# A change to a kernel

A Trainium2 kernel in raw Bass. Each change is traced through the code before it is run; then its result is given, and at the end why.

## The inputs

From the reference program:

~~~python
D_MODEL = 1024
BATCH = 1
SEQ = 128
DEPTH = 2
DEC_BATCH = 1
DEC_SEQ = 512
PAST_LEN = 128
GRID_W = 64
HEAD_DIM = 64
ATTN_WIDTH = D_MODEL // 2
ATTN_HEADS = ATTN_WIDTH // HEAD_DIM
ATTN_KV_HEADS = ATTN_HEADS // 4
ATTN_GROUP = ATTN_HEADS // ATTN_KV_HEADS
KV_WIDTH = ATTN_KV_HEADS * HEAD_DIM
HG_WIDTH = D_MODEL // 4
HG_DK = 64
HG_DV = 64
HG_HEADS = HG_WIDTH // HG_DK
FT_WIDTH = D_MODEL // 4
FT_CH = 64
FT_GROUPS = FT_WIDTH // FT_CH
MIX_WIDTH = ATTN_WIDTH + HG_WIDTH + FT_WIDTH
IN_WIDTH = ATTN_WIDTH + 2 * KV_WIDTH + 5 * HG_WIDTH + FT_WIDTH
IN_SPLITS = (
    ATTN_WIDTH,
    ATTN_WIDTH + KV_WIDTH,
    ATTN_WIDTH + 2 * KV_WIDTH,
    ATTN_WIDTH + 2 * KV_WIDTH + HG_WIDTH,
    ATTN_WIDTH + 2 * KV_WIDTH + 2 * HG_WIDTH,
    ATTN_WIDTH + 2 * KV_WIDTH + 3 * HG_WIDTH,
    ATTN_WIDTH + 2 * KV_WIDTH + 4 * HG_WIDTH,
    ATTN_WIDTH + 2 * KV_WIDTH + 5 * HG_WIDTH,
)
N_GROUPS = 4
EXPERTS_PER_GROUP = 4
N_EXPERTS = N_GROUPS * EXPERTS_PER_GROUP
~~~

The reference program's inputs, by name, type and shape:

~~~text
x_prompt: float32 [1, 128, 1024]
x_sample: float32 [1, 512, 1024]
cache_k: float32 [1, 2, 128, 2, 64]
cache_v: float32 [1, 2, 128, 2, 64]
state_fwd: float32 [1, 2, 4, 64, 64]
state_bwd: float32 [1, 2, 4, 64, 64]
c: float32 [1, 1024]
c_ctx: float32 [1024]
w_ada: float32 [2, 1024, 6144]
b_ada: float32 [2, 6144]
norm1_w: float32 [2, 1024]
norm2_w: float32 [2, 1024]
w_in: float32 [2, 1024, 2304]
q_norm_w: float32 [2, 64]
k_norm_w: float32 [2, 64]
hg_lb: float32 [2, 2, 256]
hg_norm_w: float32 [2, 64]
w_ft: float32 [2, 4, 64, 64]
w_out: float32 [2, 1024, 1024]
w_gr: float32 [2, 1024, 4]
b_gr: float32 [2, 4]
w_er: float32 [2, 1024, 16]
b_er: float32 [2, 16]
w_gate: float32 [2, 16, 1024, 256]
w_up: float32 [2, 16, 1024, 256]
w_down: float32 [2, 16, 256, 1024]
~~~

## The kernel

This version passes the check below. Parts that the changes do not touch are left out, as marked.

~~~python
from contextlib import ExitStack
import concourse.bass as bass
from concourse import mybir
ALU = mybir.AluOpType
ACT = mybir.ActivationFunctionType
AX_X = mybir.AxisListType.X
F32 = mybir.dt.float32
F32R = mybir.dt.float32r
I32 = mybir.dt.int32
U8 = mybir.dt.uint8
P = 128
D = 1024
KC = D // P
DEPTH = 2
NP, NS = 128, 512
TOK = NP + NS
TT = TOK // P
GROUPS = ((0, 0, NP), (1, NP, TOK))
HD = 64
CH = 64
NCH = TOK // CH
PROMPT_CH = NP // CH
HALVES = (32, 16, 8, 4, 2, 1)
NE, TOPK = 16, 2
NEG, EPG = 4, 4
DE = 256
MT = (TOPK * TOK + NE * (P - 1)) // P
SLOTS = MT * P
EPS = 1e-6
IN_W = 2304
BIG = 3.0e38
C_Q, C_K, C_HQ, C_HF, C_HG, C_FT = 0, 4, 5, 7, 11, 13
MIX = (0, 1, 2, 3, 11, 12, 13, 14)
RING = 5
ADA_HALF, IN_ITEMS, OUT_ITEMS = 12, 9, 4
IN_ORDER = (4, 5, 3, 7, 2, 0, 1, 8, 6)
def expert_items(l):
    s = []
    for i in range(MT + 1):
        s += [("gate", l, i), ("up", l, i)] if i < MT else []
        s += [("down", l, i - 1)] if i >= 1 else []
    return s
def weight_stream():
    s = []
    for l in range(DEPTH):
# ... lines 46 to 52 left out
        if l + 1 < DEPTH:
            s += [("ada", l + 1, ADA_HALF + i) for i in range(ADA_HALF)]
    return s
STREAM = weight_stream()
ITEM = {item: n for n, item in enumerate(STREAM)}
WB = 4
XB = 4
REST_BY = {("gate", 0): "dve", ("gate", 1): "pool", ("up", 0): "dve", ("up", 1): "dve", ("down", 0): "pool", ("down", 1): "dve"}
UNITS = [(k, l, j, h) for l in range(DEPTH) for k, _, j in expert_items(l) for h in range(2)]
UNIT = {u: n for n, u in enumerate(UNITS)}
REST_COUNT = {}
for _n, _u in enumerate(UNITS):
    REST_COUNT[_u] = 1 + sum(REST_BY[v[0], v[3]] == REST_BY[_u[0], _u[3]] for v in UNITS[:_n])
ADA_AT = (5, 7, 9, 10, 11, ADA_HALF)
PA_COND, PA_N1, PA_N2, PA_QN, PA_KN, PA_HN, PA_LB, PA_ROWS = 0, 16, 32, 48, 50, 52, 54, 62
PB0 = 64
NU = 8 * TT
N_PARAM_DMAS = 12
CONSTS = ("ident", "blockones", "ones", "rot", "tri", "dft64", "cosT", "sinT",
          "dft_s", "dft_p", "lvl", "restart", "tileno")
def shape_constants():
    import numpy as np
    c = {}
    c["ident"] = np.eye(P, dtype=np.float32)
    bo = np.zeros((P, P), np.float32)
    bo[:64, :64] = 1
    bo[64:, 64:] = 1
    c["blockones"] = bo
    c["ones"] = np.ones((P, P), np.float32)
    rot = np.zeros((P, P), np.float32)
    for m in range(P):
        if m % 32 < 16:
            rot[m + 16, m] = -1.0
        else:
            rot[m - 16, m] = 1.0
    c["rot"] = rot
    c["tri"] = np.triu(np.ones((P, P), np.float32), 1)
    k = np.arange(64)
    th = 2 * np.pi * ((k[:, None] * k[None, :]) % 64) / 64
    d64 = np.zeros((P, 2, P), np.float32)
    for b in range(2):
        d64[64 * b:64 * b + 64, 0, 64 * b:64 * b + 64] = np.cos(th)
        d64[64 * b:64 * b + 64, 1, 64 * b:64 * b + 64] = -np.sin(th)
    c["dft64"] = d64
    half = 32
    inv = (1.0 / (np.float32(10000.0) ** (np.arange(0, half, 2, dtype=np.float32) / np.float32(half)))).astype(np.float32)
    t = np.arange(NS)
    row, col = (t // 64).astype(np.float32), (t % 64).astype(np.float32)
    cosT, sinT = np.zeros((P, NS), np.float32), np.zeros((P, NS), np.float32)
    for p in range(P):
        d = p % 64
        ang = ((row if d < 32 else col) * inv[d % 16]).astype(np.float32)
        cosT[p], sinT[p] = np.cos(ang), np.sin(ang)
    c["cosT"], c["sinT"] = cosT, sinT
    def dft(n):
        i = np.arange(n)
        a = 2 * np.pi * ((i[:, None] * i[None, :]) % n) / n
        s = 1.0 / np.sqrt(n * 64.0)
        both = np.stack([np.cos(a) * s, np.sin(a) * s], 0)
        return both.reshape(2, n // P, P, n).transpose(2, 0, 1, 3).astype(np.float32).copy()
    c["dft_s"], c["dft_p"] = dft(NS), dft(NP)
    lvl = np.zeros((P, 2, len(HALVES), P), np.float32)
    s, q = np.arange(P)[:, None], np.arange(P)[None, :]
    for i, m in enumerate(HALVES):
        same = (s // (2 * m)) == (q // (2 * m))
        lvl[:, 0, i] = same & (s % (2 * m) < m) & (q % (2 * m) >= m)
        lvl[:, 1, i] = same & (s % (2 * m) >= m) & (q % (2 * m) < m)
    c["lvl"] = lvl
    c["restart"] = np.broadcast_to((np.arange(TOK) % CH != 0).astype(np.float32), (P, TOK)).copy()
    tn = np.zeros((P, 64), np.float32)
    tn[:, 0:MT] = np.arange(MT)
    tn[:, 32:36] = np.arange(4)
    tn[:, 40:40 + TT] = np.arange(TT)[None] * P + np.arange(P)[:, None]
    c["tileno"] = tn
    return c
def chunk_order(d):
    way = 1 if d == 0 else -1
    return list(range(PROMPT_CH))[::way] + list(range(PROMPT_CH, NCH))[::way]
def nth(l, n, i, ways=2):
    return l * ((n + ways - 1 - i % ways) // ways) + i // ways + 1
def all_of(eng, sems, l, n, each):
    for i in range(2):
        eng.wait_ge(sems[i], each * nth(l, n, n - 1 if (n - 1) % 2 == i else n - 2))
def _proj_unit(u):
    i, j = IN_ORDER[u // 2], u % 2
    def pair(ps):
        return ps[:, 1024 * (u % 2):1024 * (u % 2) + 1024]
    if (i, j) == (2, 1):
        return lambda pT, v, t, ps: (v[:, :, :], pair(ps)[:, 0:TOK].rearrange("p (t e) -> p t e", t=TT))
    if (i, j) == (6, 0):
        return lambda pT, v, t, ps: (t[:, 0:4, :], pair(ps).rearrange("p (t e) -> p t e", t=4))
    if (i, j) == (6, 1):
        return lambda pT, v, t, ps: (t[:, 4, :], pair(ps)[:, 0:256])
    c = 2 * i + j - (0 if i < 3 else 1 if i < 6 else 3)
    return lambda pT, v, t, ps: (pT[:, c, :], pair(ps)[:, 0:TOK])
PROJ_EVAC = [_proj_unit(u) for u in range(18)]
AFTER = {1: ("gate", 0), 2: ("gate", 1), 3: ("gate", 2), 4: ("gate", 3), 6: ("silu", 0), 7: ("silu", 1),
         8: ("silu", 2), 9: ("silu", 3), 10: ("qk", 0), 12: ("qk", 1), 13: ("qk", 2), 14: ("qk", 3), 15: ("qk", 4),
         16: ("qk", 5)}
QK_CHUNKS = (4, 0, 1, 2, 3)
GATE_CHUNKS = (5, 6, 11, 12)
PBUF = (4, 5, 8)
def build_program(nc, A, C, outs):
    y_prompt, y_sample, o_ck, o_cv, o_sf, o_sb = outs
    ctx = ExitStack()
    with ctx:
        def sb(name, shape, dt=F32):
            return ctx.enter_context(nc.sbuf_tensor(name, shape, dt))
        def sem(name):
            return ctx.enter_context(nc.semaphore(name))
        K = {n: sb("c_" + n, list(C[n].shape), U8 if n == "lvl" else F32) for n in CONSTS}
        ident, blockones, ones, rot, tri = (K[n] for n in ("ident", "blockones", "ones", "rot", "tri"))
# ... lines 165 to 167 left out
        hT_flat = hT[:, :, :].rearrange("p k t -> p (k t)")
# ... lines 169 to 172 left out
        i_tok = sb("i_tok", [P, TT, 256])
# ... lines 174 to 192 left out
        scr_at = nc.sbuf_base
        scr = sb("scr", [P, 12, TOK])
        scr_flat = scr[:, :, :].rearrange("p k t -> p (k t)")
        st = sb("st", [P, 3, 8])
        kout = scr[:, 11, 0:P]
        lgt = scr[0:NEG + NE, 5, :]
        rt = scr_flat[:, 6144:6844]
        slot_i = sb("slot_i", [P, TT, TOPK], I32)
        slot_tok = sb("slot_tok", [P, MT], I32)
        tile_e = sb("tile_e", [P, 32], I32)
        wgt = sb("wgt", [P, TT, TOPK])
        S = hT_flat[:, 0:9 * P].rearrange("p (n v) -> p n v", v=P)
        aT = hT_flat[:, 1280:2560].rearrange("p (n v) -> p n v", v=P)
        kz = hT_flat[:, 2560:2560 + 4 * TOK].rearrange("p (b h t) -> p b h t", b=2, h=2)
        lvl_f = pT_flat[:, 0:2 * len(HALVES) * P].rearrange("p (d i t) -> p d i t", d=2, t=P)
        rows = pT_flat[:, 2048:2304].rearrange("p (a b) -> p a b", a=2)
        ck_row = pT_flat[:, 2304:2304 + DEPTH * P].rearrange("p (l t) -> p l t", l=DEPTH)
        slot_row = i_tok[:, :, :].rearrange("p t e -> p (t e)").rearrange("p (i s) -> p i s", s=P)
        slot_tile = v_tok[:, :, :].rearrange("p t e -> p (t e)")[:, 0:TT * TOPK * MT].rearrange("p (i j) -> p i j", j=MT)
        xg = pT_flat[:, 0:XB * D].rearrange("p (b d) -> p b d", b=XB)
        sg = pT_flat[:, 4096:4608].rearrange("p (b f) -> p b f", b=2)
        hid = pT_flat[:, 4608:5120].rearrange("p (b f) -> p b f", b=2)
        yb = pT_flat[:, 5632:7680].rearrange("p (b d) -> p b d", b=2)
# ... lines 216 to 218 left out
        ps = ctx.enter_context(nc.psum_tensor("ps", [P, 8 * 512], F32))
# ... lines 220 to 223 left out
        def bank(b, n=512, off=0):
            return ps[:, b * 512 + off:b * 512 + off + n]
        h_dram = nc.dram_tensor("h_rows", (TOK, D), F32).ap()
        y_dram = nc.dram_tensor("y_rows", (SLOTS, D), F32).ap()
# ... lines 228 to 236 left out
        nsq = sem("nsq"); nsum = sem("nsum"); nrs = sem("nrs"); nscaled = sem("nscaled"); h_ok = sem("h_ok")
        proj_ps = sem("proj_ps"); proj_act = sem("proj_act"); proj_dve = sem("proj_dve")
        qsq = sem("qsq"); qsum = sem("qsum"); qrs = sem("qrs"); qnorm = sem("qnorm")
        qrot = sem("qrot"); qcos = sem("qcos"); qk_ok = sem("qk_ok")
        ck_ps = sem("ck_ps"); ck_sb = sem("ck_sb"); cache_out = sem("cache_out"); ko_sb = sem("ko_sb"); rt_e = sem("rt_e")
        sc_ps = sem("sc_ps"); sc_max = sem("sc_max"); sc_exp = sem("sc_exp"); sc_norm = sem("sc_norm")
        pt_ps = sem("pt_ps"); pt_sb = sem("pt_sb"); av_ps = sem("av_ps"); av_sb = sem("av_sb")
        sl_e = sem("sl_e"); sl_ok = sem("sl_ok")
        gt_in = sem("gt_in"); gt_e = sem("gt_e"); gt_den = sem("gt_den"); gt_ln = sem("gt_ln"); gt_ok = sem("gt_ok")
        dk_d = sem("dk_d"); dk_e = sem("dk_e"); dk_ok = sem("dk_ok")
        lv_d = sem("lv_d"); lv_e = sem("lv_e"); lv_ok = sem("lv_ok")
        g_ps = sem("g_ps"); kz_zero = sem("kz_zero"); dg_in = sem("dg_in"); g_used = sem("g_used"); s_ok = sem("s_ok")
        inter_ps = sem("inter_ps"); intra_ps = sem("intra_ps")
        on_sq = sem("on_sq"); on_sum = sem("on_sum"); on_rs = sem("on_rs"); on_ok = sem("on_ok")
        state_out = sem("state_out")
        f_ab = sem("f_ab"); f_abs = sem("f_abs"); f_z = sem("f_z"); f_zs = sem("f_zs"); f_o = sem("f_o"); f_os = sem("f_os")
        op_ps = sem("op_ps"); x_mid = sem("x_mid")
        lgt_ps = sem("lgt_ps"); lgt_sb = sem("lgt_sb"); lg_ps = sem("lg_ps"); lg_sb = sem("lg_sb"); rt_m = sem("rt_m"); rk_ps = sem("rk_ps"); rt_ok = sem("rt_ok")
        hr_ps = sem("hr_ps"); hr_sb = sem("hr_sb"); hr_out = [sem(f"hr_out{i}") for i in range(2)]
        tb_in = sem("tb_in"); tb_ps = sem("tb_ps"); tb_ok = sem("tb_ok")
        xg_in = [sem(f"xg_in{i}") for i in range(XB)]; xg_ps = sem("xg_ps"); xg_sb = sem("xg_sb")
# ... lines 258 to 263 left out
        N_CONST = len(CONSTS) - 1
        def item_dmas(n):
            kind, l, i = STREAM[n]
            return 4 if kind == "in" and IN_ORDER[i] < 2 else 3 if kind == "out" else 1
# ... lines 268 to 271 left out
        def free_slot(eng, n):
            kind, l, i = STREAM[n]
            if kind == "ada":
                eng.wait_ge(ada_ps, l * 2 * ADA_HALF + i + 1)
            elif kind == "in":
                eng.wait_ge(proj_ps, 2 * (l * IN_ITEMS + i + 1))
            elif kind == "out":
                eng.wait_ge(op_ps, 2 * (l * OUT_ITEMS + i + 1))
            else:
                for h in range(2):
                    eng.wait_ge(w_lo[REST_BY[kind, h]], REST_COUNT[kind, l, i, h])
        def multiplied(eng, kind, l, i):
            eng.wait_ge(w_used, UNIT[kind, l, i, 1] + 1)
        def unit_parts(kind, l, i, h):
            return slot(ITEM[kind, l, i])[:, 1024 * h:1024 * h + 1024], w_split[UNIT[kind, l, i, h] % WB]
        def rest(eng, engine, name, kind, l, i, h):
            src, dst = unit_parts(kind, l, i, h)
            eng.wait_ge(w_hi, UNIT[kind, l, i, h] + 1)
            engine.tensor_tensor(dst[:, 1, :], src, dst[:, 0, :], ALU.subtract).then_inc(w_lo[name], 1)
        def slot(n):
            return ring[:, n % RING, :]
        def x_whole(eng, l):
            if l == 0:
                eng.wait_ge(xt_act, 3)
                eng.wait_ge(xt_dve, 2)
            else:
                eng.wait_ge(x_new, KC * TT * l)
        block = ctx.enter_context(nc.Block())
        @block.sync
        def _(sp):
# ... lines 302 to 306 left out
            def next_item(n):
                if n >= RING:
                    free_slot(sp, n - RING)
                return slot(n), slot_in[n % RING]
            experts = [None, None]
            for n, (kind, l, i) in enumerate(STREAM):
# ... lines 313 to 316 left out
                elif kind == "in":
                    w_in = A["w_in"][l].rearrange("(k p) n -> p k n", p=P)
                    c0 = IN_ORDER[i]
                    if c0 < 2:
                        view = dst.rearrange("p (k c b j) -> p k c b j", k=KC, c=2, b=2)
                        for b in range(2):
                            for c in range(2):
                                at = 256 * b + 128 * c0 + 64 * c
                                sp.dma_start(view[:, :, c, b, :], w_in[:, :, at:at + 64]).then_inc(s, 16)
                    else:
                        sp.dma_start(cols, w_in[:, :, 256 * c0:256 * c0 + 256]).then_inc(s, 16)
# ... lines 328 to 349 left out
        def _(pool):
            steps = [0]
            def seq(ins):
                steps[0] += 1
                ins.then_inc(pool_step, 1)
                pool.wait_ge(pool_step, steps[0])
            nc.gpsimd.memset(wft[:], 0.0).then_inc(zero_done, 1)
            nc.gpsimd.memset(s_init[:], 0.0).then_inc(zero_done, 1)
            nc.gpsimd.memset(eps_t[:], EPS).then_inc(zero_done, 1)
            pool.wait_ge(zero_done, 3)
            for l in range(DEPTH):
# ... lines 361 to 368 left out
                pool.dma_start(br[0:1, l, NEG:], A["b_er"][l:l + 1]).then_inc(late_in, 16)
            pool.wait_ge(consts_in, 16 * N_CONST)
            for l in range(DEPTH):
                for i, c in enumerate(QK_CHUNKS):
                    n = l * 5 + i
                    pool.wait_ge(qnorm, n + 1)
                    if n >= 2:
                        pool.wait_ge(qk_ok, n - 1)
                    nc.gpsimd.tensor_tensor(scr[:, 2 + i % 2, 0:NS], pT[:, c, NP:], K["cosT"][:], ALU.mult).then_inc(qcos, 1)
                pool.wait_ge(proj_ps, 18 * (l + 1))
                nc.gpsimd.memset(hT_flat[:, 2560:], 0.0).then_inc(kz_zero, 1)
                for p in range(2):
                    for d in range(2):
                        u = (l * 2 + p) * 2 + d
                        if p == 0 and d == 0:
                            pool.wait_ge(gt_ok, 4 * l + 4)
                            pool.wait_ge(qk_ok, 5 * (l + 1))
                        b = pT[:, C_HF + 2 * d + p, :]
                        for i, m in enumerate(HALVES):
                            if i == 2:
                                if u % 4 == 0:
                                    pool.wait_ge(pt_ps, NU * (l + 1))
                                    pool.wait_ge(sl_ok, 4 * (l + 1))
                                if u >= 1:
                                    pool.wait_ge(g_ps, 9 * (u - 1) + 3)
                                nc.gpsimd.tensor_tensor(scr[:, 4, :], pT[:, C_HQ + p, :], decayed[:, 2 * d + p, :],
                                                        ALU.mult).then_inc(dg_in, 1)
                            n = u * 6 + i
                            if n >= 2:
                                pool.wait_ge(lv_ok, 3 * (n - 1))
                            bv = b.rearrange("p (n m) -> p n m", m=2 * m)
                            dv = scr[:, 2 + i % 2, :].rearrange("p (n m) -> p n m", m=2 * m)
                            nb = TOK // (2 * m)
                            if d == 0:
                                ref = bv[:, :, m - 1:m].to_broadcast([P, nb, m])
                                q, k = slice(m, 2 * m), slice(0, m)
                            else:
                                ref = bv[:, :, m:m + 1].to_broadcast([P, nb, m])
                                q, k = slice(0, m), slice(m, 2 * m)
                            nc.gpsimd.tensor_tensor(dv[:, :, q], bv[:, :, q], ref, ALU.subtract).then_inc(lv_d, 1)
                            nc.gpsimd.tensor_tensor(dv[:, :, k], ref, bv[:, :, k], ALU.subtract).then_inc(lv_d, 1)
                pool.wait_ge(tb_ok, l + 1)
                all_of(pool, hr_out, l, TT, 16)
                def gather(j):
                    if j >= XB:
                        pool.wait_ge(xg_ps, l * MT + j - XB + 1)
                    pool.indirect_dma_start(xg[:, j % XB, :], None, h_dram,
                                            bass.IndirectOffsetOnAxis(ap=slot_tok[:, j:j + 1], axis=0)).then_inc(xg_in[j % XB], 16)
# ... lines 417 to 441 left out
        def _(act):
            steps = [0]
            def seq(ins):
                steps[0] += 1
                ins.then_inc(act_step, 1)
                act.wait_ge(act_step, steps[0])
            def A_(out, in_, f, **kw):
                return nc.scalar.activation(out, in_, f, **kw)
            r0 = rows[:, 0, :]
            n_par = 0
            for src, at, cnt in (("c_ctx", PA_COND, 8), ("c", PA_COND + 8, 8)):
                v = A[src] if src == "c_ctx" else A[src][0]
                act.dma_start(r0[at:at + cnt, :], v.rearrange("(k p) -> k p", p=P)).then_inc(params_in, 16)
                n_par += 1
            for src, at in (("norm1_w", PA_N1), ("norm2_w", PA_N2)):
                act.dma_start(r0[at:at + 16, :], A[src].rearrange("l (k p) -> (l k) p", p=P)).then_inc(params_in, 16)
                n_par += 1
            for src, at in (("q_norm_w", PA_QN), ("k_norm_w", PA_KN), ("hg_norm_w", PA_HN)):
                for b in range(2):
                    act.dma_start(r0[at:at + 2, 64 * b:64 * b + 64], A[src]).then_inc(params_in, 16)
                    n_par += 1
            act.dma_start(r0[PA_LB:PA_LB + 8, :], A["hg_lb"].rearrange("l d (k p) -> (l d k) p", p=P)).then_inc(params_in, 16)
# ... lines 464 to 498 left out
            def ada(l, half, first=0, end=ADA_HALF):
                for i in range(first, end):
                    n = (2 * l + half) * ADA_HALF + i
                    act.wait_ge(ada_ps, n + 1)
                    if n >= 2:
                        act.wait_ge(ada_tr, n - 1)
                    A_(mrow[:, i % 2, :], bank(4 + i % 2, 256)[0:2, :], ACT.Copy).then_inc(ada_sb, 1)
            def evacuated(l, u):
                act.wait_ge(proj_act if u % 2 == 0 else proj_dve, 9 * l + u // 2 + 1)
            def gate(l, i):
                n = 4 * l + i
                act.wait_ge(gt_in, 2 * (n + 1))
                for j in range(2):
                    A_(scr[:, 2 + j, :], scr[:, 4 + j, :], ACT.Exp).then_inc(gt_e, 1)
                act.wait_ge(gt_den, n + 1)
                A_(scr[:, 6, :], scr[:, 7, :], ACT.Ln).then_inc(gt_ln, 1)
                if l > 0:
                    A_(scr[:, 8, :], scr[:, 9, :], ACT.Ln).then_inc(gt_ln, 1)
            def silu(l, i):
                n = 4 * l + i
                if n >= 2:
                    act.wait_ge(sl_ok, n - 1)
                evacuated(l, 4 + i)
                A_(scr[:, i % 2, :], pT[:, GATE_CHUNKS[i], :], ACT.Exp, scale=-1.0).then_inc(sl_e, 1)
# ... lines 523 to 537 left out
            for l in range(DEPTH):
# ... lines 539 to 542 left out
                for u in range(18):
                    if u % 2 == 0:
                        act.wait_ge(proj_ps, 18 * l + u + 1)
                        dst, src = PROJ_EVAC[u](pT, v_tok, i_tok, ps)
                        A_(dst, src, ACT.Copy).then_inc(proj_act, 1)
# ... lines 548 to 575 left out
                for p in range(2):
                    for d in range(2):
                        u = (l * 2 + p) * 2 + d
                        act.wait_ge(gt_ok, 4 * l + 4)
                        if u >= 1:
                            act.wait_ge(dk_ok, 2 * u)
                            act.wait_ge(s_ok, 8 * u)
                        A_(scr[:, 8, :], pT[:, C_HF + 2 * d + p, :], ACT.Exp).then_inc(dk_e, 1)
                        act.wait_ge(dk_d, u + 1)
                        A_(scr[:, 10, :], scr[:, 10, :], ACT.Exp).then_inc(dk_e, 1)
                        for i in range(6):
                            n = u * 6 + i
                            act.wait_ge(lv_d, 2 * (n + 1))
                            A_(scr[:, 2 + i % 2, :], scr[:, 2 + i % 2, :], ACT.Exp).then_inc(lv_e, 1)
                        act.wait_ge(s_ok, 8 * (u + 1))
                        for h in range(2):
                            hs = slice(64 * h, 64 * h + 64)
                            act.dma_start((o_sf, o_sb)[d][0, l, 2 * p + h], S[hs, 1, hs]).then_inc(state_out, 16)
                    n = 2 * l + p
                    act.wait_ge(intra_ps, 2 * n + 2)
                    r = scr[:, 0, :]
                    A_(r, ps[:, 3072:3072 + TOK], ACT.Square).then_inc(on_sq, 1)
                    act.wait_ge(on_sum, n + 1)
                    seq(A_(r, ps[:, 0:TOK], ACT.Ln, scale=1.0 / HD, bias=eps_t[:, 0:1]))
# ... lines 600 to 606 left out
                act.wait_ge(lgt_ps, l + 1)
                A_(lgt, ps[0:NEG + NE, 0:TOK], ACT.Copy).then_inc(lgt_sb, 1)
                for t in range(TT):
                    n = l * TT + t
# ... lines 611 to 623 left out
                def rounded(kind, i, h):
                    u = UNIT[kind, l, i, h]
                    src, dst = unit_parts(kind, l, i, h)
                    if h == 0:
                        act.wait_ge(slot_in[ITEM[kind, l, i] % RING], landed[ITEM[kind, l, i]])
                    if u >= WB:
                        act.wait_ge(w_used, u - WB + 1)
                    A_(dst[:, 0, :], src, ACT.Copy).then_inc(w_hi, 1)
# ... lines 632 to 666 left out
                def weigh(t):
                    act.wait_ge(y_in[t % 2], 32 * nth(l, TT, t))
                    A_(y1[:, t % 2, :], y1[:, t % 2, :], ACT.Copy, scale=wgt[:, t, 0:1]).then_inc(y_w, 1)
                def output(t):
                    act.wait_ge(fin_ps, t + 1)
                    A_(xrow[:, t, :], ps[:, 2048 + 1024 * (t % 2):2048 + 1024 * (t % 2) + D], ACT.Copy).then_inc(fin_sb, 1)
                    act.wait_ge(fin_sb, t + 1)
                    dst = y_prompt[0] if t == 0 else y_sample[0, (t - 1) * P:t * P, :]
                    act.dma_start(dst, xrow[:, t, :]).then_inc(fin_out, 16)
# ... lines 676 to 690 left out
        def _(dve):
            steps = [0]
            V = nc.vector
            def seq(ins):
                steps[0] += 1
                ins.then_inc(dve_step, 1)
                dve.wait_ge(dve_step, steps[0])
# ... lines 698 to 723 left out
            def norm(l, which):
                n0 = (l * 2 + which) * KC
                dve.wait_ge(nrs, 2 * l + which + 1)
                rs = scr[:, 2, :]
                for k in range(KC):
                    for g, a, b in GROUPS:
                        r = rs[:, NS:] if g == 0 else rs[:, 0:NS]
                        V.scalar_tensor_tensor(hT[:, k, a:b], xT[:, k, a:b], amul[:, l, which, k, g:g + 1], r,
                                               ALU.mult, ALU.mult).then_inc(nscaled, 1)
            def modulations(l, half):
                dve.wait_ge(ada_tr, (2 * l + half + 1) * ADA_HALF)
                at = PB0 + 48 * l + 24 * half
                bias = par[:, at:at + 24].unsqueeze(2).to_broadcast([P, 24, 2])
                seq(V.tensor_tensor(mods[:, l, 3 * half:3 * half + 3].rearrange("p s k g -> p (s k) g"),
                                    bank(7, 48).rearrange("p (n g) -> p n g", g=2), bias, ALU.add))
                at = (PA_N1, PA_N2)[half] + 8 * l
                w = par[:, at:at + 8].unsqueeze(2).to_broadcast([P, KC, 2])
                V.scalar_tensor_tensor(amul[:, l, half], mods[:, l, 3 * half + 1], 1.0, w, ALU.add, ALU.mult).then_inc(mods_ok, 1)
                dve.wait_ge(mods_ok, 2 * l + half + 1)
            def evacuated(l, u):
                dve.wait_ge(proj_act if u % 2 == 0 else proj_dve, 9 * l + u // 2 + 1)
            def silu(l, i):
                c, n, e = GATE_CHUNKS[i], 4 * l + i, scr[:, i % 2, :]
                dve.wait_ge(sl_e, n + 1)
                seq(V.tensor_scalar(e, e, 1.0, None, ALU.add))
                seq(V.reciprocal(e, e))
                V.tensor_tensor(pT[:, c, :], pT[:, c, :], e, ALU.mult).then_inc(sl_ok, 1)
# ... lines 751 to 792 left out
            for l in range(DEPTH):
# ... lines 794 to 797 left out
                for u in range(18):
                    if u % 2 == 1:
                        dve.wait_ge(proj_ps, 18 * l + u + 1)
                        dst, src = PROJ_EVAC[u](pT, v_tok, i_tok, ps)
                        V.tensor_copy(dst, src).then_inc(proj_dve, 1)
# ... lines 803 to 827 left out
                                      bank(6 + (i - 3) % 2, P)[64 * b:64 * b + 64, :]).then_inc(av_sb, 1)
                def decay_keys(p, d):
                    u = (l * 2 + p) * 2 + d
                    end = CH - 1 if d == 0 else 0
                    bv = pT[:, C_HF + 2 * d + p, :].rearrange("p (n m) -> p n m", m=CH)
                    if u >= 1:
                        dve.wait_ge(g_ps, 9 * (u - 1) + 1)
                    V.tensor_tensor(scr[:, 10, :].rearrange("p (n m) -> p n m", m=CH),
                                    bv[:, :, end:end + 1].to_broadcast([P, NCH, CH]), bv, ALU.subtract).then_inc(dk_d, 1)
                dve.wait_ge(kz_zero, l + 1)
                decay_keys(0, 0)
                for p in range(2):
                    for d in range(2):
                        u = (l * 2 + p) * 2 + d
                        q, k = pT[:, C_HQ + p, :], decayed[:, 2 * d + p, :]
                        eb, qd, kd = scr[:, 8, :], scr[:, 9, :], scr[:, 10, :]
                        end = CH - 1 if d == 0 else 0
                        dve.wait_ge(dk_e, 2 * (u + 1))
                        V.tensor_tensor(kd, kd, k, ALU.mult).then_inc(dk_ok, 1)
# ... lines 847 to 849 left out
                        def level(i):
                            m = HALVES[i]
                            n = u * 6 + i
                            dve.wait_ge(lv_e, n + 1)
                            if n >= 2:
                                dve.wait_ge(g_ps, (n - 2) // 6 * 9 + (n - 2) % 6 + 4)
                            def halves(x, which):
                                return x.rearrange("p (n m) -> p n m", m=2 * m)[:, :, which]
                            qs, ks = (slice(m, 2 * m), slice(0, m)) if d == 0 else (slice(0, m), slice(m, 2 * m))
                            e = scr[:, 2 + i % 2, :]
                            V.tensor_tensor(halves(scr[:, 6 + i % 2, :], qs), halves(q, qs), halves(e, qs), ALU.mult).then_inc(lv_ok, 1)
                            for h in range(2):
                                hs = slice(64 * h, 64 * h + 64)
                                V.tensor_tensor(halves(kz[hs, i % 2, h, :], ks), halves(k[hs, :], ks), halves(e[hs, :], ks),
                                                ALU.mult).then_inc(lv_ok, 1)
                        g0 = u * 9
                        level(0)
                        level(1)
                        dve.wait_ge(g_ps, g0 + 1)
                        if p == 0 and d == 0:
                            dve.wait_ge(cache_out, 16 * 2 * (l + 1))
                        V.tensor_copy(scr[:, 11, :], ps[:, 1536 * ((g0) % 2):1536 * ((g0) % 2) + TOK]).then_inc(g_used, 1)
                        dve.wait_ge(g_ps, g0 + 2)
                        o = 1536 * ((g0 + 1) % 2)
                        if u >= 1:
                            dve.wait_ge(state_out, 32 * u)
                        for i, cnt in ((1, 4), (0, 5)):
                            ins = V.tensor_tensor(S[:, i::2, :], ps[:, o + 1024 * i:o + 1024 * i + cnt * P].rearrange("p (n v) -> p n v", v=P),
                                                  blockones[:].unsqueeze(1).to_broadcast([P, cnt, P]), ALU.mult)
                            if i == 1:
                                seq(ins)
                        ins.then_inc(g_used, 1)
                        dve.wait_ge(g_used, g0 + 2)
                        order = chunk_order(d)
                        def state(j):
                            ch = order[j]
                            prev = s_init[:, l, d, p, :] if j == PROMPT_CH else S[:, j - 1, :]
                            if 8 * u + j > 1:
                                dve.wait_ge(s_ok, 8 * u + j - 1)
                            V.scalar_tensor_tensor(S[:, j, :], prev, eb[:, ch * CH + end:ch * CH + end + 1], S[:, j, :],
                                                   ALU.mult, ALU.add).then_inc(s_ok, 1)
                        for i in range(7):
                            g = g0 + 2 + i
                            o = 1536 * (g % 2)
                            dve.wait_ge(g_ps, g + 1)
                            if i == 0:
                                if u >= 1:
                                    dve.wait_ge(intra_ps, u)
                                V.tensor_tensor(aT, ident[:].unsqueeze(1).to_broadcast([P, 10, P]),
                                                ps[:, o:o + 10].unsqueeze(2).to_broadcast([P, 10, P]), ALU.mult).then_inc(g_used, 1)
                            else:
                                m, n = HALVES[i - 1], CH // HALVES[i - 1]
                                qs = slice(m, 2 * m) if d == 0 else slice(0, m)
                                def queries(x):
                                    return x.rearrange("p a (n m) -> p a n m", m=2 * m)[:, :, :, qs]
                                mask = queries(K["lvl"][:, d, i - 1:i, :]).to_broadcast([P, 2 * TT, n, m])
                                dve.wait_ge(g_used, g)
                                V.copy_predicated(queries(aT), mask,
                                                  queries(ps[:, o:o + 1280].rearrange("p (a t) -> p a t", t=P))).then_inc(g_used, 1)
                            if 1 <= i <= 4:
                                level(i + 1)
# ... lines 911 to 936 left out
                R = lambda at, n: rt[:, at:at + n]
# ... lines 938 to 948 left out
                def first_max(vals, mx, onehot):
                    seq(V.tensor_reduce(mx, vals, AX_X, ALU.max))
                    seq(V.tensor_tensor(t4, vals, mx.to_broadcast([P, TT, 4]), ALU.is_lt))
                    seq(V.scalar_tensor_tensor(t4, t4, 8.0, iota4, ALU.mult, ALU.add))
                    seq(V.tensor_reduce(s5, t4, AX_X, ALU.min))
                    seq(V.tensor_tensor(onehot, iota4, s5.to_broadcast([P, TT, 4]), ALU.is_equal))
# ... lines 955 to 1086 left out
        def _(pe):
            mm = nc.tensor.matmul
            def item(n):
                pe.wait_ge(slot_in[n % RING], landed[n])
                return slot(n)
            def columns(out, lhs, rhs, parts, start, stop, **kw):
                for a, b in parts:
                    ins = mm(out[:, a:b], lhs, rhs[:, a:b], start=start, stop=stop, **kw)
                return ins
            WIDE = ((0, 512), (512, TOK))
# ... lines 1097 to 1112 left out
            def norm(l, which):
                n0 = (l * 2 + which) * KC
                for k in range(KC):
                    pe.wait_ge(nsq, n0 + k + 1)
                    sq = scr[:, k % 2, :]
                    mm(bank(5), ones[:], sq[:, NP:], start=(k == 0), stop=(k == KC - 1))
                    mm(bank(6, NP), ones[:], sq[:, 0:NP], start=(k == 0), stop=(k == KC - 1)).then_inc(nsum, 1)
            def ada(l, half, first, end):
                for i in range(first, end + (end == ADA_HALF)):
# ... lines 1122 to 1135 left out
            def output(t):
                pe.wait_ge(x_new, KC * (TT * (DEPTH - 1) + t + 1))
                if t >= 2:
                    pe.wait_ge(fin_sb, t - 1)
                if t == 0:
                    pe.wait_ge(dn_sb, MT * DEPTH)
                for k in range(KC):
                    last = nc.tensor.transpose(ps[:, 2048 + 1024 * (t % 2) + k * P:2048 + 1024 * (t % 2) + (k + 1) * P],
                                               xT[:, k, t * P:(t + 1) * P], ident[:])
                last.then_inc(fin_ps, 1)
# ... lines 1146 to 1148 left out
            for l in range(DEPTH):
# ... lines 1150 to 1154 left out
                def unit(u):
                    if u >= 2:
                        pe.wait_ge(proj_act if u % 2 == 0 else proj_dve, 9 * l + (u - 2) // 2 + 1)
                    return ps[:, 1024 * (u % 2):1024 * (u % 2) + 1024]
                def qk(i):
                    if i < 5:
                        n = l * 5 + i
                        pe.wait_ge(qsq, n + 1)
                        if i >= 1:
                            pe.wait_ge(qrs, n)
                        columns(ps[:, 3072:4096], blockones[:], scr[:, i % 2, :], WIDE, True, True).then_inc(qsum, 1)
                    if i >= 1:
                        n, c = l * 5 + i - 1, QK_CHUNKS[i - 1]
                        pe.wait_ge(qnorm, n + 1)
                        if i >= 3:
                            pe.wait_ge(qk_ok, n - 1)
                        mm(bank(4 + (i - 1) % 2), rot[:], pT[:, c, NP:], start=True, stop=True).then_inc(qrot, 1)
                for i, c0 in enumerate(IN_ORDER):
                    w = item(ITEM["in", l, i]).rearrange("p (k n) -> p k n", k=KC)
                    for j in range(2):
# ... lines 1175 to 1181 left out
                        else:
# ... lines 1183 to 1186 left out
                            for s, t in enumerate(tiles):
                                for k in range(KC):
                                    last = mm(out[:, s * width:(s + 1) * width], hT[:, k, t * P:(t + 1) * P],
                                              w[:, k, a:a + width], start=(k == 0), stop=(k == KC - 1))
                        last.then_inc(proj_ps, 1)
                        if u in AFTER and AFTER[u][0] == "qk":
                            qk(AFTER[u][1])
# ... lines 1194 to 1237 left out
                for p in range(2):
                    for d in range(2):
# ... lines 1240 to 1243 left out
                        def buffer(g):
                            if g >= 2:
                                pe.wait_ge(g_used, g - 1)
                            return ps[:, 1536 * (g % 2):1536 * (g % 2) + 1536]
                        if d == 0 and u > 0:
# ... lines 1249 to 1251 left out
                        for t in range(TT):
                            last = nc.tensor.transpose(out[:, t * P:(t + 1) * P], scr[:, 10, t * P:(t + 1) * P], ident[:])
                        last.then_inc(g_ps, 1)
                        out = buffer(g0 + 1)
                        pe.wait_ge(g_used, g0 + 1)
                        order = chunk_order(d)
                        for i in range(9):
                            t, h = order[i] // 2, slice(64 * (order[i] % 2), 64 * (order[i] % 2) + 64)
                            at = 1024 * (i % 2) + (i // 2) * P
                            last = mm(out[:, at:at + P], scr[h, 11, t * P:(t + 1) * P],
                                      i_tok[h, t, p * P:(p + 1) * P], start=True, stop=True)
                        last.then_inc(g_ps, 1)
                        for i in range(7):
                            g = g0 + 2 + i
                            out = buffer(g)
                            if i == 0:
                                pe.wait_ge(dg_in, u + 1)
                                for t in range(TT):
                                    last = mm(out[:, t:t + 6:5], scr[:, 4, t * P:(t + 1) * P], blockones[:, 0:P:64], start=True, stop=True)
                            else:
                                pe.wait_ge(lv_ok, 3 * (u * 6 + i))
                                for h in range(2):
                                    for t in range(TT):
                                        last = mm(out[:, (h * TT + t) * P:(h * TT + t + 1) * P], kz[:, (i - 1) % 2, h, t * P:(t + 1) * P],
                                                  scr[:, 6 + (i - 1) % 2, t * P:(t + 1) * P], start=True, stop=True)
                            last.then_inc(g_ps, 1)
                            if i == 5:
                                pe.wait_ge(s_ok, 8 * (u + 1))
                                pe.wait_ge(dk_ok, 2 * u + 2)
                                for j, ch in enumerate(order):
                                    if j == 0:
                                        continue
                                    state = (S[:, 0, :] if j == 1 else s_init[:, l, d, p, :] if j == PROMPT_CH
                                             else S[:, j - 1, :])
                                    last = mm(ps[:, 3072 + ch * CH:3072 + (ch + 1) * CH], state,
                                              scr[:, 9, ch * CH:(ch + 1) * CH], start=(d == 0 and ch in (1, 8)),
                                              stop=False, skip_group_check=True)
                                last.then_inc(inter_ps, 1)
                        pe.wait_ge(g_used, g0 + 9)
                        for h in range(2):
                            for t in range(TT):
                                last = mm(ps[64 * h:64 * h + 64, 3072 + t * P:3072 + (t + 1) * P],
                                          i_tok[:, t, p * P + 64 * h:p * P + 64 * h + 64], aT[:, h * TT + t, :],
                                          start=False, stop=(d == 1), skip_group_check=True)
                        last.then_inc(intra_ps, 1)
                    n = 2 * l + p
                    pe.wait_ge(on_sq, n + 1)
                    pe.wait_ge(g_used, (u + 1) * 9)
                    columns(ps[:, 0:1024], blockones[:], scr[:, 0, :], WIDE, True, True).then_inc(on_sum, 1)
                pe.wait_ge(on_ok, 2 * (l + 1))
                for p in range(2):
                    for s in range(2):
                        last = mm(bank(6, P, (2 * p + s) * P), K["dft64"][:, s, :], wft[:, l, p, :], start=True, stop=True)
                last.then_inc(f_ab, 1)
                pe.wait_ge(f_abs, l + 1)
                for p in range(2):
                    for t in range(TT):
                        last = mm(ps[:, 1536 * p + 256 * t:1536 * p + 256 * t + 256], pT[:, C_FT + p, t * P:(t + 1) * P],
                                  scr_flat[:, 256 * p:256 * p + 256], start=True, stop=True)
                    last.then_inc(f_z, 1)
# ... lines 1312 to 1376 left out
                def products(out, x, w, start, stop):
                    mm(out, x[0], w[0], start=start, stop=False)
                    mm(out, x[0], w[1], start=False, stop=False)
                    return mm(out, x[1], w[0], start=False, stop=stop)
                def unit_split(kind, i, h):
                    pe.wait_ge(w_lo[REST_BY[kind, h]], REST_COUNT[kind, l, i, h])
                    return w_split[UNIT[kind, l, i, h] % WB]
# ... lines 1384 to 1441 left out
_INS = ["x_prompt", "x_sample", "cache_k", "cache_v", "state_fwd", "state_bwd", "c", "c_ctx", "w_ada", "b_ada",
        "norm1_w", "norm2_w", "w_in", "q_norm_w", "k_norm_w", "hg_lb", "hg_norm_w", "w_ft", "w_out",
        "w_gr", "b_gr", "w_er", "b_er", "w_gate", "w_up", "w_down"]
_OUTS = [(1, NP, D), (1, NS, D), (1, DEPTH, NP, 2, HD), (1, DEPTH, NP, 2, HD), (1, DEPTH, 4, HD, HD), (1, DEPTH, 4, HD, HD)]
def kernel(**inputs):
# ... lines 1447 to 1452 left out
    for name in _INS:
        a = _np.ascontiguousarray(inputs[name])
        arrays[f"in_{name}_dram"] = a
        A[name] = nc.dram_tensor(f"in_{name}_dram", a.shape, _mybir.dt.from_np(a.dtype), kind="ExternalInput").ap()
    for name, a in shape_constants().items():
        arrays[f"const_{name}_dram"] = a
        C[name] = nc.dram_tensor(f"const_{name}_dram", a.shape, _mybir.dt.from_np(a.dtype), kind="ExternalInput").ap()
    outs = [nc.dram_tensor(f"out_{i}_dram", s, _mybir.dt.float32, kind="ExternalOutput").ap() for i, s in enumerate(_OUTS)]
# ... lines 1461 to 1464 left out
~~~

## The check

Each version is built for the chip and then run in the instruction-level simulator with its race detector on. The run must end, and the outputs must be finite and agree with the reference within bounds. A version can fail by a data race, a semaphore race, a deadlock, NaN or inf, wrong values, a read of memory that it has not written, or a refusal by the build. The simulator fills memory that was never written with NaN and refuses most reads of bytes that still belong to an earlier tile.

## Change 1, to the kernel above

~~~diff
--- before.py
+++ after.py
@@ -203,7 +203,7 @@
         wgt = sb("wgt", [P, TT, TOPK])
         S = hT_flat[:, 0:9 * P].rearrange("p (n v) -> p n v", v=P)
         aT = hT_flat[:, 1280:2560].rearrange("p (n v) -> p n v", v=P)
-        kz = hT_flat[:, 2560:2560 + 4 * TOK].rearrange("p (b h t) -> p b h t", b=2, h=2)
+        kk = hT_flat[:, 2560:2560 + 2 * TOK].rearrange("p (b t) -> p b t", b=2)
         lvl_f = pT_flat[:, 0:2 * len(HALVES) * P].rearrange("p (d i t) -> p d i t", d=2, t=P)
         rows = pT_flat[:, 2048:2304].rearrange("p (a b) -> p a b", a=2)
         ck_row = pT_flat[:, 2304:2304 + DEPTH * P].rearrange("p (l t) -> p l t", l=DEPTH)
@@ -245,7 +245,7 @@
         gt_in = sem("gt_in"); gt_e = sem("gt_e"); gt_den = sem("gt_den"); gt_ln = sem("gt_ln"); gt_ok = sem("gt_ok")
         dk_d = sem("dk_d"); dk_e = sem("dk_e"); dk_ok = sem("dk_ok")
         lv_d = sem("lv_d"); lv_e = sem("lv_e"); lv_ok = sem("lv_ok")
-        g_ps = sem("g_ps"); kz_zero = sem("kz_zero"); dg_in = sem("dg_in"); g_used = sem("g_used"); s_ok = sem("s_ok")
+        g_ps = sem("g_ps"); dg_in = sem("dg_in"); g_used = sem("g_used"); s_ok = sem("s_ok")
         inter_ps = sem("inter_ps"); intra_ps = sem("intra_ps")
         on_sq = sem("on_sq"); on_sum = sem("on_sum"); on_rs = sem("on_rs"); on_ok = sem("on_ok")
         state_out = sem("state_out")
@@ -375,8 +375,6 @@
                     if n >= 2:
                         pool.wait_ge(qk_ok, n - 1)
                     nc.gpsimd.tensor_tensor(scr[:, 2 + i % 2, 0:NS], pT[:, c, NP:], K["cosT"][:], ALU.mult).then_inc(qcos, 1)
-                pool.wait_ge(proj_ps, 18 * (l + 1))
-                nc.gpsimd.memset(hT_flat[:, 2560:], 0.0).then_inc(kz_zero, 1)
                 for p in range(2):
                     for d in range(2):
                         u = (l * 2 + p) * 2 + d
@@ -395,7 +393,7 @@
                                                         ALU.mult).then_inc(dg_in, 1)
                             n = u * 6 + i
                             if n >= 2:
-                                pool.wait_ge(lv_ok, 3 * (n - 1))
+                                pool.wait_ge(lv_ok, 2 * (n - 1))
                             bv = b.rearrange("p (n m) -> p n m", m=2 * m)
                             dv = scr[:, 2 + i % 2, :].rearrange("p (n m) -> p n m", m=2 * m)
                             nb = TOK // (2 * m)
@@ -834,7 +832,6 @@
                         dve.wait_ge(g_ps, 9 * (u - 1) + 1)
                     V.tensor_tensor(scr[:, 10, :].rearrange("p (n m) -> p n m", m=CH),
                                     bv[:, :, end:end + 1].to_broadcast([P, NCH, CH]), bv, ALU.subtract).then_inc(dk_d, 1)
-                dve.wait_ge(kz_zero, l + 1)
                 decay_keys(0, 0)
                 for p in range(2):
                     for d in range(2):
@@ -858,10 +855,7 @@
                             qs, ks = (slice(m, 2 * m), slice(0, m)) if d == 0 else (slice(0, m), slice(m, 2 * m))
                             e = scr[:, 2 + i % 2, :]
                             V.tensor_tensor(halves(scr[:, 6 + i % 2, :], qs), halves(q, qs), halves(e, qs), ALU.mult).then_inc(lv_ok, 1)
-                            for h in range(2):
-                                hs = slice(64 * h, 64 * h + 64)
-                                V.tensor_tensor(halves(kz[hs, i % 2, h, :], ks), halves(k[hs, :], ks), halves(e[hs, :], ks),
-                                                ALU.mult).then_inc(lv_ok, 1)
+                            V.tensor_tensor(halves(kk[:, i % 2, :], ks), halves(k, ks), halves(e, ks), ALU.mult).then_inc(lv_ok, 1)
                         g0 = u * 9
                         level(0)
                         level(1)
@@ -1269,11 +1263,12 @@
                                 for t in range(TT):
                                     last = mm(out[:, t:t + 6:5], scr[:, 4, t * P:(t + 1) * P], blockones[:, 0:P:64], start=True, stop=True)
                             else:
-                                pe.wait_ge(lv_ok, 3 * (u * 6 + i))
-                                for h in range(2):
-                                    for t in range(TT):
-                                        last = mm(out[:, (h * TT + t) * P:(h * TT + t + 1) * P], kz[:, (i - 1) % 2, h, t * P:(t + 1) * P],
-                                                  scr[:, 6 + (i - 1) % 2, t * P:(t + 1) * P], start=True, stop=True)
+                                pe.wait_ge(lv_ok, 2 * (u * 6 + i))
+                                for t in range(TT):
+                                    for h in range(2):
+                                        hs = slice(64 * h, 64 * h + 64)
+                                        last = mm(out[:, (h * TT + t) * P:(h * TT + t + 1) * P], kk[hs, (i - 1) % 2, t * P:(t + 1) * P],
+                                                  scr[hs, 6 + (i - 1) % 2, t * P:(t + 1) * P], start=True, stop=True)
                             last.then_inc(g_ps, 1)
                             if i == 5:
                                 pe.wait_ge(s_ok, 8 * (u + 1))
@@ -1288,8 +1283,8 @@
                                               stop=False, skip_group_check=True)
                                 last.then_inc(inter_ps, 1)
                         pe.wait_ge(g_used, g0 + 9)
-                        for h in range(2):
-                            for t in range(TT):
+                        for t in range(TT):
+                            for h in range(2):
                                 last = mm(ps[64 * h:64 * h + 64, 3072 + t * P:3072 + (t + 1) * P],
                                           i_tok[:, t, p * P + 64 * h:p * P + 64 * h + 64], aT[:, h * TT + t, :],
                                           start=False, stop=(d == 1), skip_group_check=True)
~~~

### Trace

1. The hunks in order.
- `kz` (hT_flat columns 2560..5120, [P,2,2,640]) becomes `kk` (columns 2560..3840, [P,2,640]).
- Semaphore `kz_zero` is deleted.
- Pool loses `wait_ge(proj_ps, 18*(l+1))` and the memset of `hT_flat[:, 2560:]`.
- Pool's `lv_ok` wait goes from `3*(n-1)` to `2*(n-1)`.
- DVE loses `wait_ge(kz_zero, l+1)` before `decay_keys(0, 0)`.
- `level` writes `kk[:, i%2, :]` at the `ks` halves in one 128-partition instruction; `lv_ok` rises by 2 a level.
- PE waits `lv_ok >= 2*(u*6+i)`; the level matmuls take 64-partition operands, with t outside and h inside.
- The intra matmuls swap to t outside, h inside.

2. The `lv_ok` counts. Level n leaves `lv_ok` at 2(n+1). PE at i=1, u=0 needs level 0 and waits for 2. At i=3, u=3 it needs n=20 and waits 2·21=42. At the last, u=7, i=6, it waits 96, which is 48 levels times 2. Pool at n=2 rewrites `scr[:, 2]`, read by level 0, and waits 2·1=2; at n=47 it waits 92, the end of level 45. Only DVE increments `lv_ok`. Every count is reached and names the right level.

3. The removed waits. Is the write of `kk` still ordered after the projection matmuls that read `hT[:, k, ...]`? Columns 2560..3840 are `hT[:, 4:6, :]`. DVE's loop `for u in range(18)` waits `proj_ps >= 18*l+u+1` for odd u; u=17 gives 18(l+1), the value pool waited for. That wait precedes `level(0)` in DVE's stream and closes the question for `kk`, `S` and `aT`. Pool's next writes go to `scr[:, 2 + i % 2]` behind `gt_ok` and `qk_ok`, both kept.

4. Who writes `kk` before the first read? `level(0)` with d=0, m=32 writes `halves(kk[:, 0, :], slice(0, 32))`: tokens 0..31 of every 64. PE at i=1 reads `kk[hs, 0, t*P:(t+1)*P]`, all 128 tokens. Tokens 32..63 of each block are not written under `kk`. The same bytes belong to tensor `hT`, and `norm` writes `hT[:, k, a:b]` for all k and both groups, so they hold normalized activations, finite and written. `kk` is a view of `hT`, so after that write no other tensor owns the bytes.

5. Do the stale columns reach a result? `out[s, t] = Σ kk[c, s]·scr[c, 6+.., t]`: a stale key column s spoils only output row s. The copy is `copy_predicated(queries(aT), mask, ...)`, and `lvl[:, 0, i]` is 1 only for `s % (2m) < m` and `q % (2m) >= m`; for d=1 the halves are mirrored, matching `ks`. Stale rows are masked out. The zeros formerly served to blank the other head's 64 channels; the `hs` slice on both operands now removes those channels from the contraction. Values are unchanged.

6. Ordering of the stale reads. The last writer is `norm` or an earlier `level`; PE's wait on `lv_ok` follows both. The overwrite of `kk[:, i%2]` by level n waits `g_ps >= (n-2)//6*9 + (n-2)%6 + 4`: n=2 gives 4, and group g=3 (i=1, reader of level 0) makes `g_ps` 4. n=8 gives 13, group g=12, i=1 of u=1. The increment sits on the last matmul, and the Trainium skill, "PSUM — Partial Sum Buffer", states that matmuls start and complete in program order. The buffer is free when rewritten.

7. Operand legality. `kk[hs]` and `scr[hs]` start at the same partition, 0 or 64, with K=64, M=128, N=128, fp32. The new DVE instruction has both inputs and the output starting at partition 0. Each output is 128 columns at a multiple of 128, inside one bank.

8. Banks of the level matmuls. h=0 and h=1 are now different row tiles (rows 0 and 64) writing all 128 partitions. The Trainium skill, "PSUM — Partial Sum Buffer", states that different row tiles may not access one bank at the same time and that software must synchronize them. The buffer base is 0 (g even) or 1536 (g odd, bank 3), so the relative bank is (h·5+t)·128 // 512:
- t=0: h0 column 0, bank 0; h1 column 640, bank 1.
- t=1: h0 128, bank 0; h1 768, bank 1.
- t=2: h0 256, bank 0; h1 896, bank 1.
- t=3: h0 384, bank 0; h1 1024, bank 2.
- t=4: h0 512, bank 1; h1 1152, bank 2.

The bank sequence is 0,1,0,1,0,1,0,2,1,2. No two neighbours share a bank. Bank 1, however, is written by row tile 64 at (t=0..2, h=1) and by row tile 0 at (t=4, h=0).

9. Is (t=2,h=1) ordered against (t=4,h=0)? Between them stand (t=3,h=0) and (t=3,h=1), and no semaphore wait: the only wait of the group is `pe.wait_ge(lv_ok, ...)` before the loop. Program-order start and completion does not exclude overlap; the Trainium skill, "TensorE: Matmul & The Clock Gate", shows matmuls in different row groups running concurrently a few ns apart. An indirect argument exists: (t=3,h=1) uses rows 64..127 after (t=2,h=1), and (t=4,h=0) starts after (t=3,h=1). If same-row matmuls do not overlap, (t=2,h=1) has left the array by then. The Trainium skill does not say that its PSUM writes have drained at that point.

10. Comparison with the existing row-tiled loop. There `at = 1024*(i%2) + (i//2)*P`, and `order[i] % 2` alternates with i. For d=0: even i (rows 0) writes 0..640, banks 0 and 1; odd i (rows 64) writes 1024..1536, bank 2. For d=1 the order 1,0,9,8,7,… also alternates. Each row tile owns its banks throughout, and the matching reader uses `o + 1024*i`. The new loop lacks this separation in bank 1 (absolute bank 1 at g even, bank 4 at g=3, the first such group).

11. Across groups. Group g reuses the buffer of g−2 behind `pe.wait_ge(g_used, g - 1)`, which follows DVE's read of g−2. Adjacent groups use banks 0..2 and 3..5. No cross-group conflict arises.

12. The intra swap. Outputs `ps[64h:64h+64, 3072+t*P]` are column tiles on disjoint quadrants with K=128, all `start=False`; each element still gets one addition per pass. The last instruction is again (h=1, t=4) and carries `intra_ps`. Written-bits are untouched by the order.

13. Left out: whether lines 847-849, 1240-1243 or 1249-1251 name `kz` is not printed; the diff shows no such hunk.

14. Weighing. Counts, stale reads, values and removed waits all close. The open fault is bank 1 of each level buffer: two row tiles write the same bank and quadrants inside one group with no semaphore between (t=2,h=1) and (t=4,h=0). It is met first at l=0, u=0, i=1 (g=3, bank 4), and it is present on every schedule since it lies in PE's own stream. The two intervening matmuls may be enough to separate the writes, which leaves room for a pass. The forecast is a PSUM bank conflict reported as a data race.

Verdict before the run: it fails with a data race (chance of passing: 42 in 100).

### Result

The version failed with a data race.

~~~text
PsumBankConflict: PSUM bank conflict (core 0): PE WRITE(ps) and the earlier PE WRITE(ps) both use PSUM bank 4, partitions 0-31, and nothing orders them: the earlier instruction is PE instruction #1069 and engine PE is only synchronized with PE instructions through #1058. PSUM collision: two Tensor Engine matmuls from different row tiles (stationary operands at SBUF partitions 64 and 0, tiling mode 64x128) write the same PSUM bank quadrant (partitions 0-127 and 0-127) without ordering. The PE array runs different row tiles of one tiling mode concurrently; on trn2 this is NRT error 1004 (PSUM_COLLISION) at 4 or more fp32 columns per matmul and silently wrong sums at 1-2 columns.
Prior Instruction I-9488 :  PE Matmult out=[dt.float32@ps_set+2432:[[4096, 128], [1, 128]]] in=[dt.float32@scr_set+495616:[[7680, 64], [1, 128]], dt.float32@hT_set+330496:[[5120, 64], [1, 128]]] start_tensor_calc=True stop_tensor_calc=True tile_size=(64, 128) tile_position=(64, 0) 
Current Instruction I-9491 :  PE Matmult out=[dt.float32@ps_set+2048:[[4096, 128], [1, 128]]] in=[dt.float32@scr_set+4352:[[7680, 64], [1, 128]], dt.float32@hT_set+3072:[[5120, 64], [1, 128]]] start_tensor_calc=True stop_tensor_calc=True tile_size=(64, 128) tile_position=(0, 0) 
~~~

## Trying a fix

Steps 8, 9 and 14 found this fault. Columns 2432 and 2048 are `(t=2,h=1)` and `(t=4,h=0)` at base 1536, both in bank 4, from row tiles 64 and 0. Three banks cannot separate five 128-column blocks per head, so with this placement and order a completion wait or an explicit drain between those two matmuls is needed.

~~~diff
--- before.py
+++ after.py
@@ -246,5 +246,5 @@
         dk_d = sem("dk_d"); dk_e = sem("dk_e"); dk_ok = sem("dk_ok")
         lv_d = sem("lv_d"); lv_e = sem("lv_e"); lv_ok = sem("lv_ok")
-        g_ps = sem("g_ps"); dg_in = sem("dg_in"); g_used = sem("g_used"); s_ok = sem("s_ok")
+        g_ps = sem("g_ps"); lv_row = sem("lv_row"); dg_in = sem("dg_in"); g_used = sem("g_used"); s_ok = sem("s_ok")
         inter_ps = sem("inter_ps"); intra_ps = sem("intra_ps")
         on_sq = sem("on_sq"); on_sum = sem("on_sum"); on_rs = sem("on_rs"); on_ok = sem("on_ok")
@@ -1268,6 +1268,10 @@
                                     for h in range(2):
                                         hs = slice(64 * h, 64 * h + 64)
+                                        if t == 4 and h == 0:
+                                            pe.wait_ge(lv_row, u * 6 + i)
                                         last = mm(out[:, (h * TT + t) * P:(h * TT + t + 1) * P], kk[hs, (i - 1) % 2, t * P:(t + 1) * P],
                                                   scr[hs, 6 + (i - 1) % 2, t * P:(t + 1) * P], start=True, stop=True)
+                                        if t == 2 and h == 1:
+                                            last.then_inc(lv_row, 1)
                             last.then_inc(g_ps, 1)
                             if i == 5:
~~~

Each level group raises `lv_row` once, at `(t=2,h=1)`, so `u * 6 + i` is exactly the count reached, from 1 to 48. All row-64 writes to the shared bank then complete before `(t=4,h=0)`. The other two banks have one row tile each, and `g_used` orders buffer reuse. The semaphore takes the place of `kz_zero`. Remaining risks are a conflict this one hid, such as in the swapped intra loop, or a use of the removed zeros in left-out lines. Chance of passing: 87 in 100.

The patched version passed the check.

The run confirms that a completion wait before `(t=4,h=0)` closes the reported conflict, and no second fault showed; the patched version was not run on a chip. The patch cures the fault. It keeps all of the change and gives up only the overlap of `(t=4,h=0)`, and of what PE issues after it, with `(t=2,h=1)` and the matmuls before that one. No other printed place needs mending: in the `scr[h, 11, ...]` loop each row tile has its own banks.

## Why change 1 failed

The rule that decides the case comes from the Trainium skill, "PSUM — Partial Sum Buffer": different row tiles must not write one bank at once, and software must synchronize them. In the passing kernel the same columns were written by 128-row matmuls on the zero-padded `kz`, a single row tile. By that page, overlapping writes of this kind raise error 1004 on trn2; whether this pair overlaps on a chip is not run.

The trace in hindsight. The forecast was right. Steps 8 and 9 decided it, and they hold on the banks and on the pair. Step 9 is wrong in one detail: `out = buffer(g)` also waits on `g_used` before the loop, so the `lv_ok` wait is not the group's only one; still, no wait stands between the two writes. The result settles the doubt of steps 9 and 14 for the check only: two matmuls in between do not count as ordering. The patched version keeps the stale `kk` columns, the removed `kz_zero` waits, the `lv_ok` counts and the intra swap, and its pass is consistent with steps 2 to 6 and 12. Step 7 took `hT` as fp32 although its declaration is left out; the message prints `dt.float32@hT_set` and bears it out.

To carry over. When a change narrows matmul operands to partition slices such as 0..63 and 64..127, compute the PSUM bank of every output in the group, not only of neighbours. Where two row tiles of one tiling mode write the same quadrants of one bank, the later write must be ordered after the earlier matmul's completion, for example by a semaphore wait on it, by an explicit drain, or by a chain through another engine, as `g_used` gives across the groups.
